# A change to a kernel

A Trainium2 kernel in raw Bass. Each change is traced through the code before it is run; then its result is given, and at the end why.

## The inputs

From the reference program:

~~~python
D_MODEL = 1024
BATCH = 1
SEQ = 512
DEPTH = 2
DEC_BATCH = 8
DEC_SEQ = 8
PAST_LEN = 1024
PAGE_SIZE = 128
MIX_WIDTH = D_MODEL
HEAD_DIM = 64
NSA_HEADS = 8
NSA_KV_HEADS = 2
NSA_GROUP = NSA_HEADS // NSA_KV_HEADS
NSA_WIDTH = NSA_HEADS * HEAD_DIM
KV_WIDTH = NSA_KV_HEADS * HEAD_DIM
CMP_STRIDE = 16
CMP_BLOCK = 2 * CMP_STRIDE
CMP_HIDDEN = 4 * HEAD_DIM
SLC_BLOCK = 64
SLC_TOP_N = 16
WINDOW = 512
SLC_QBLK = 64
WIN_QBLK = 128
FORCED_SCORE = 1.0e4
N_KV_SLOTS = 4
HG_WIDTH = MIX_WIDTH - NSA_WIDTH
HG_HEADS = 4
HG_DK = HG_WIDTH // HG_HEADS
HG_DV = HG_DK
HG_CHUNK = 32
D_FF = 4 * D_MODEL
ROPE_THETA = 10000.0
EPS = 1e-6
PROJ_SIZES = [NSA_WIDTH] + [KV_WIDTH] * 6 + [3 * NSA_HEADS] + [HG_WIDTH] * 4
IN_WIDTH = sum(PROJ_SIZES)
kernel_name = 'nsa_hgrn2_parallel_hybrid_step'
_drawn_inputs = setup_inputs
def setup_inputs(seed: int = 0) -> dict:
    key = jax.random.key(seed)
    ks = jax.random.split(key, 24)
    n_pages = PAST_LEN // PAGE_SIZE
    n_used = DEC_BATCH * n_pages
    n_pool = n_used + n_used // 4
    win_buf = min(WINDOW, PAST_LEN)
    def nrm(k, shape, scale):
        return scale * jax.random.normal(k, shape, jnp.float32)
    def gain(k, shape):
        return 1.0 + nrm(k, shape, 0.02)
    page_table = jax.random.permutation(ks[5], n_pool)[:n_used].reshape(DEC_BATCH, n_pages).astype(jnp.int32)
    return {
        'x_prompt': nrm(ks[0], (BATCH, SEQ, D_MODEL), 1.0),
        'x_sample': nrm(ks[1], (DEC_BATCH, DEC_SEQ, D_MODEL), 1.0),
        'cache_nsa_kv': nrm(ks[2], (DEPTH, n_pool, PAGE_SIZE, N_KV_SLOTS, NSA_KV_HEADS, HEAD_DIM), 1.0),
        'cache_win_kv': nrm(ks[3], (DEPTH, DEC_BATCH, win_buf, 2, NSA_KV_HEADS, HEAD_DIM), 1.0),
        'state_hgrn': nrm(ks[4], (DEPTH, DEC_BATCH, HG_HEADS, HG_DK, HG_DV), 0.5),
        'page_table': page_table,
        'attn_norm_g': gain(ks[6], (DEPTH, D_MODEL)),
        'w_in': nrm(ks[7], (DEPTH, D_MODEL, IN_WIDTH), D_MODEL ** -0.5),
        'q_norm_g': gain(ks[8], (DEPTH, HEAD_DIM)),
        'k_norm_g': gain(ks[9], (DEPTH, 3, HEAD_DIM)),
        'cmp_pos': nrm(ks[10], (DEPTH, 2, CMP_BLOCK, HEAD_DIM), 0.1),
        'cmp_w1': nrm(ks[11], (DEPTH, 2, CMP_BLOCK * HEAD_DIM, CMP_HIDDEN), (CMP_BLOCK * HEAD_DIM) ** -0.5),
        'cmp_b1': nrm(ks[12], (DEPTH, 2, CMP_HIDDEN), 0.01),
        'cmp_w2': nrm(ks[13], (DEPTH, 2, CMP_HIDDEN, HEAD_DIM), CMP_HIDDEN ** -0.5),
        'hg_lb_param': nrm(ks[14], (DEPTH, HG_WIDTH), 0.1),
        'hg_norm_g': gain(ks[15], (DEPTH, HG_DV)),
        'w_out': nrm(ks[16], (DEPTH, MIX_WIDTH, D_MODEL), MIX_WIDTH ** -0.5),
        'mlp_norm_g': gain(ks[17], (DEPTH, D_MODEL)),
        'w_up': nrm(ks[18], (DEPTH, D_MODEL, D_FF), D_MODEL ** -0.5),
        'w_down': nrm(ks[19], (DEPTH, D_FF, D_MODEL), D_FF ** -0.5),
    }
def setup_inputs(seed=0):
    import zlib
    import numpy as np
    out = dict(_drawn_inputs(seed))
    spreads = {}
    factors = {'q_norm_g': 8.0, 'k_norm_g': 3.837, 'cmp_b1': 8.0, 'hg_norm_g': 6.23, 'mlp_norm_g': 3.662}
    for name, (base, spread) in spreads.items():
        noise = np.random.default_rng([zlib.crc32(name.encode()), seed]).standard_normal(out[name].shape)
        drawn = base * np.exp(spread * noise) if base else spread * noise
        out[name] = jnp.asarray(drawn.astype(out[name].dtype))
    for name, factor in factors.items():
        out[name] = (out[name] * factor).astype(out[name].dtype)
    return out
~~~

## The kernel

This version passes the check below. Parts that the changes do not touch are left out, as marked.

~~~python
from contextlib import ExitStack
import numpy as np
import concourse.bass as bass
from concourse import mybir
F32 = mybir.dt.float32
F32R = mybir.dt.float32r
BF16 = mybir.dt.bfloat16
I32 = mybir.dt.int32
U32 = mybir.dt.uint32
ALU = mybir.AluOpType
ACT = mybir.ActivationFunctionType
AX = mybir.AxisListType.X
P = 128
DM = 1024
KC = DM // P
SEQ = 512
NB = 8
DT = 8
NS = NB * DT
N = SEQ + NS
HALF = N // 2
NT = SEQ // P
TT = NT + 1
DEPTH = 2
HD = 64
NH = 8
NKV = 2
# ... lines 28 to 31 left out
HH = 4
# ... lines 33 to 43 left out
SLOT = 4096
EPS = 1e-6
NEG = -1e30
C_Q, C_KV, C_WIN, C_HQ, C_HF, C_HI, C_HG, C_END = 0, 512, 1024, 1304, 1816, 2328, 2840, 3352
# ... lines 48 to 52 left out
    cols = []
# ... lines 54 to 78 left out
    rows = np.arange(P)
# ... lines 80 to 92 left out
    return np.concatenate(cols, axis=1)
# ... lines 94 to 96 left out
def build(nc, x_prompt, x_sample, cache_nsa_kv, cache_win_kv, state_hgrn, page_table,
# ... lines 98 to 101 left out
    with ExitStack() as ctx:
        def sb(name, cols, dt=F32):
# ... lines 104 to 106 left out
        def sem(name):
            if name not in sems:
                sems[name] = sem_scope.enter_context(nc.semaphore(name))
            return sems[name]
        lasting = {}
        def lasting_sem(name):
            if name not in lasting:
                lasting[name] = ctx.enter_context(nc.semaphore(name))
            return lasting[name]
        made = {}
        def step(eng, ins, name):
            made[name] = made.get(name, 0) + 1
            ins.then_inc(sem(name), 1)
            eng.wait_ge(sem(name), made[name])
        cst = sb("cst", CONSTANTS.shape[1])
        pages = ctx.enter_context(nc.sbuf_tensor("pages", [1, NB * NPG], I32))
        XT = sb("XT", KC * N)[:, :].rearrange("p (c n) -> p c n", c=KC)
        OT_ = sb("OT", KC * N)
        OT = OT_[:, :].rearrange("p (c n) -> p c n", c=KC)
        rstd = sb("rstd", N)
# ... lines 127 to 131 left out
        gain = sb("gain", 3 * HD)
        psum = ctx.enter_context(nc.psum_tensor("bank", [P, 8 * 512], F32))
        bank = [psum[:, i * 512:(i + 1) * 512] for i in range(8)]
        def cutter(tensor, start=0):
            at = [start]
            def cut(n):
                at[0] += n
                assert at[0] <= tensor.shape[1], at
                return tensor[:, at[0] - n:at[0]]
            return cut
        def const(name, rows=P):
            o, w = CONST_W[name]
            return cst[0:rows, o:o + w]
        ident, ones, ones64 = const("ident"), const("ones"), const("ones64")
# ... lines 146 to 149 left out
        def bc(ap, n):
            return ap.unsqueeze(2).to_broadcast([ap.shape[0], ap.shape[1], n])
# ... lines 152 to 180 stand in the diff
                                       (mlp_norm_g[l].rearrange("(c p) -> c p", p=P), KC, G_MLP),
                                       (hg_norm_g[l].rearrange("(c p) -> c p", p=P), 1, G_HG),
                                       (cmp_b1[l].rearrange("k (c p) -> (k c) p", p=P), 4, P_B1),
                                       (hg_lb_param[l].rearrange("(c p) -> c p", p=P), HH, P_LB)):
                        act.dma_start(rows[r + c0:r + c0 + w, :], src).then_inc(sem("rows_loaded"), 16)
                    for kv in range(NKV):
                        act.dma_start(rows[r + G_KC:r + G_KC + 1, kv * HD:(kv + 1) * HD], k_norm_g[l, 0:1, :]
                                      ).then_inc(sem("rows_loaded"), 16)
                act.wait_ge(sem("lb_centred"), 1)
# ... lines 190 to 224 stand in the diff
                step(dve, dve.tensor_copy(lbt[:, 0:8].rearrange("p (l c) -> p l c", l=DEPTH), turned[:, :, P_LB:NROW]),
                     "dve_done")
                step(dve, dve.tensor_tensor(lbt[:, 8:12], lbt[:, 0:4], lbt[:, 4:8], ALU.max), "dve_done")
                step(dve, dve.tensor_tensor(lbt[:, 16:20], lbt[:, 0:4], lbt[:, 8:12], ALU.subtract), "dve_done")
                step(dve, dve.tensor_tensor(lbt[:, 20:24], lbt[:, 4:8], lbt[:, 8:12], ALU.subtract), "lb_centred")
                dve.wait_ge(sem("lb_exp"), 1)
                step(dve, dve.tensor_tensor(lbt[:, 8:12], lbt[:, 16:20], lbt[:, 20:24], ALU.add), "dve_done")
                step(dve, dve.reciprocal(lbt[:, 12:16], lbt[:, 8:12]), "dve_done")
                step(dve, dve.tensor_tensor(lbt[:, 16:20], lbt[:, 16:20], lbt[:, 12:16], ALU.mult), "dve_done")
                step(dve, dve.tensor_tensor(lbt[:, 20:24], lbt[:, 20:24], lbt[:, 12:16], ALU.mult), "dve_done")
                step(dve, dve.tensor_tensor(lbt[:, 24:28], lbt[:, 16:20], lbt[:, 20:24], ALU.add), "dve_done")
                step(dve, dve.tensor_tensor(lbt[:, 24:28], lbt[:, 24:28], lbt[:, 16:20], ALU.subtract), "dve_done")
                step(dve, dve.tensor_scalar(lbt[:, 28:32], lbt[:, 24:28], -1.0, 1.0, ALU.mult, ALU.add), "dve_done")
                step(dve, dve.tensor_scalar(lbt[:, 32:36], lbt[:, 24:28], 1e-15, None, ALU.max), "dve_done")
# ... lines 239 to 243 left out
                    step(dve, dve.tensor_tensor(lbt[:, ln:ln + 4], lbt[:, ln:ln + 4], lbt[:, 8:12], ALU.add), "dve_done")
                dve.tensor_copy(par_all[:, 1, P_LBA:P_LBA + 4], lbt[:, 32:36])
                dve.tensor_copy(par_all[:, 1, P_OM:P_OM + 4], lbt[:, 28:32])
                dve.tensor_copy(par_all[:, 1, P_LNOM:P_LNOM + 4], lbt[:, 36:40])
# ... lines 248 to 270 stand in the diff
            if i >= 2:
# ... lines 272 to 278 stand in the diff
            wh, wl = S.granule(S.wh, i, w), S.granule(S.wl, i, w)
# ... lines 280 to 288 left out
        def first_products(pe, banks, S, i, w, done, counts, second_half=None, operand=None):
            wh, wl = S.granule(S.wh, i, w), S.granule(S.wl, i, w)
            ah, al = operand or (S.ah, S.al)
            for c in range(KC):
                pe.wait_ge(sem(done), counts(c))
                if second_half and c == KC // 2:
                    pe.wait_ge(sem(second_half), 1)
                for u in range(4):
                    out, cols, n = banks[u][:, 0:HALF], slice(u // 2 * P, (u // 2 + 1) * P), halves(u % 2)
                    pe.matmul(out, wh[:, c, cols], ah[:, c, n], start=(c == 0), stop=False)
                    pe.matmul(out, wh[:, c, cols], al[:, c, n], start=False, stop=False)
                    ins = pe.matmul(out, wl[:, c, cols], ah[:, c, n], start=False, stop=(c == KC - 1))
                    if c == KC - 1:
# ... lines 302 to 309 stand in the diff
            act.activation(sq[c % 2], XT[:, c, :], ACT.Square).then_inc(sem(name + "_squared"), 1)
# ... lines 311 to 315 left out
        def gained_hi(act, name, S, g, c):
            act.activation(S.ah[:, c, :], XT[:, c, :], ACT.Copy, scale=col(g + c)).then_inc(sem(name + "_hi"), 1)
# ... lines 318 to 337 left out
                def _(pool):
                    for a, b in zip(firsts, ends):
                        pool.sem_clear(range(a, b))
            made.clear()
        clear_semaphores()
# ... lines 343 to 349 stand in the diff
            kvw_tok = cut(TT * (512 + WINW)).rearrange("p (t c) -> p t c", t=TT)
            kv_tok = kvw_tok[:, :, 0:512]
            win_tok = kvw_tok[:, :, 512:512 + WINW]
            R_HI = TT * 512 + TT * WINW
            hi_tok = cut(TT * 512).rearrange("p (t c) -> p t c", t=TT)
            q_tok = cut(TT * 512).rearrange("p (t c) -> p t c", t=TT)
# ... lines 356 to 363 left out
            FT = [hf, hq, hg]
            TOK = ([(q_tok, C_Q + j * GW, GW, j) for j in range(2)] + [(kvw_tok, C_KV + j * GWX, GWX, j) for j in range(3)]
                   + [(hi_tok, C_HI + j * GW, GW, j) for j in range(2)])
            ktok = [kv_tok[:, :, 256:384], win_tok[:, :, 0:128]]
            G1 = ([(c + j * GW, GW) for j in range(2) for c in (C_HF, C_HQ, C_HG)]
                  + [(c, w) for _, c, w, _ in TOK])
            NG1F = 6
            NF = NG1F * 4
            NTOK = len(TOK) * TT
            HACT = 16
            PB = 6
            def units_before(i):
                return 4 * i if i <= NG1F else NF + TT * (i - NG1F)
            proj_scope = ExitStack()
# ... lines 378 to 393 stand in the diff
                    for i, g in enumerate((q_norm_g[bass.ds(l, 1)], k_norm_g[bass.ds(l, 1), 1], k_norm_g[bass.ds(l, 1), 2])):
                        sp.dma_start(gain[:, i * HD:(i + 1) * HD], g.to_broadcast([P, HD])).then_inc(sem("gain_loaded"), 16)
# ... lines 396 to 432 stand in the diff
                        pe.matmul(bank[0][:, HALF + t:HALF + t + 1], rstd[:, tok], ones[:, 0:1], start=True, stop=True)
# ... lines 434 to 440 stand in the diff
                                        halves(s)).then_inc(sem("p_done"), 1)
                    for n in range(NTOK):
# ... lines 443 to 449 stand in the diff
                        out = bank[2 + u % PB][:, 0:w]
                        for c in range(KC):
                            pe.matmul(out, S1.ah[:, c, tok], wh[:, c, :], start=(c == 0), stop=False)
                            pe.matmul(out, S1.ah[:, c, tok], wl[:, c, :], start=False, stop=False)
                            ins = pe.matmul(out, S1.al[:, c, tok], wh[:, c, :], start=False, stop=(c == KC - 1))
# ... lines 455 to 463 stand in the diff
                        square(act, "n1", sq1, c)
                    split_hi(act, S1, 1, G1[1][1], 0)
                    norm_logs(act, "n1")
                    act.activation(rstd[:, :], rstd[:, :], ACT.Exp, scale=-0.5).then_inc(sem("n1_rstd"), 1)
# ... lines 468 to 479 left out
                    def keep_tokens(n):
                        i, t = n // TT, n % TT
                        u = NF + n
                        dst, _, w, j = TOK[i]
# ... lines 484 to 515 left out
                    def keep_up_to(end):
                        for u in range(kept[0], end):
                            if u < NF:
                                keep_features(u)
                            else:
                                keep_tokens(u - NF)
                        kept[0] = max(kept[0], end)
# ... lines 523 to 546 left out
                    def decays(h):
                        k = h % 2
                        t0, t2, t3, t6 = tmp[k]
                        vec, done = sem(f"hg_vec{k}"), sem(f"hg_act{k}")
# ... lines 551 to 553 left out
                        act.activation(kd[:, h, :], kd[:, h, :], ACT.Exp).then_inc(done, 1)
                        act.activation(dec[:, h, :], dec[:, h, :], ACT.Exp).then_inc(done, 1)
# ... lines 556 to 558 left out
                    for h in (0, 2):
                        if h:
                            keep_up_to(NF)
# ... lines 562 to 574 stand in the diff
                        add_square(dve, "n1", sq1, c)
                    for x in (kv_tok, win_tok, q_tok):
                        dve.memset(x[NS:P, NT, :], 0.0)
                    dve.memset(qkr, 1.0).then_inc(sem("qk_cleared"), 1)
                    dve.wait_ge(sem("n1_rstd"), 1)
                    def magnitudes(h):
                        dve.wait_ge(sem("proj_kept"), NF // 2 if h < 2 else NF)
# ... lines 582 to 589 left out
                        step(dve, dve.tensor_scalar(t4, z, 0.0, col(P_LNOM + h), ALU.min, ALU.add), "dve_done")
# ... lines 591 to 596 left out
                        step(dve, dve.tensor_tensor(t4, t4, t0, ALU.subtract), "dve_done")
                        step(dve, dve.tensor_scalar(t0, t4, col(P_LBA + h), None, ALU.subtract), "dve_done")
                        step(dve, dve.scalar_tensor_tensor(t0, t0, -1.0, t0, ALU.mult, ALU.min), "dve_done")
# ... lines 600 to 608 left out
                        step(dve, dve.scalar_tensor_tensor(t4, t4, col(P_LBA + h), t0, ALU.max, ALU.add), "dve_done")
# ... lines 610 to 613 left out
                        step(dve, dve.tensor_copy(dec[:, h, 16:24], bs[:, :, DT - 1]), "dve_done")
# ... lines 615 to 622 left out
                        step(dve, dve.tensor_tensor(kd[:, h, :], hf[:, h, :], kd[:, h, :], ALU.mult), "dve_done")
# ... lines 624 to 626 left out
                    for h in (0, 2):
# ... lines 628 to 644 stand in the diff
            cut = cutter(OT_)
            VmS = cut(HH * 4 * P)[0:NS].rearrange("p (h j e) -> p h j e", h=HH, j=4)
# ... lines 647 to 653 stand in the diff
            def tokens_of(t):
                return slice(t * P, t * P + rows_of(t))
            with nc.Block() as block:
# ... lines 657 to 873 left out
                        step(dve, dve.tensor_scalar(s_out[s], bank[3][:, 0:P], m[:, 0:1], None, ALU.mult), "dve_done")
# ... lines 875 to 908 left out
                def _(pool):
                    for h in range(HH):
# ... lines 911 to 917 stand in the diff
            QT = cut(NG * N).rearrange("p (g n) -> p g n", g=NG)
            KT = cut(2 * N).rearrange("p (b n) -> p b n", b=2)
# ... lines 920 to 931 left out
            def turn_views(k, t):
                r = rows_of(t)
                n = NG if k < 2 else 2
                dst = (QN, QT, KT)[k][:, :, t * P:t * P + r]
# ... lines 936 to 938 left out
            NEXT = NCP + 2
# ... lines 940 to 948 stand in the diff
            VC = cut(4 * P).rearrange("p (a c) -> p a c", a=4)
# ... lines 950 to 984 left out
                def _(pool):
                    pool.memset(W2, 0.0).then_inc(sem("w2_cleared"), 1)
                    pool.wait_ge(sem("gate_made"), 1)
                    for n in range(NA):
                        t, b, g = AU[n]
                        w = (t + 1) * P
                        pool.wait_ge(sem("rsum_inverted"), n + 1)
                        for v in range(NKV):
                            x = probs[n % 4][:, v * 512:v * 512 + w]
                            c = 3 * (v * NG + g) + 1 + b
                            pool.tensor_scalar(x, x, rinv[:, 2 * n + v:2 * n + v + 1], gate[:, t, c:c + 1], ALU.mult, ALU.mult
                                               ).then_inc(sem("probs_scaled"), 1)
# ... lines 997 to 1099 left out
                    step(dve, dve.tensor_scalar(gate, gate, 1.0, None, ALU.add), "dve_done")
# ... lines 1101 to 1125 left out
                def _(sp):
                    for p in range(1, 4):
                        sp.wait_ge(sem("pt_done" if p == 1 else "ct_done"), 4 if p == 1 else 8 * (p - 1))
                        load_chunks(sp, p)
# ... lines 1130 to 1161 left out
                            pe.wait_ge(sem("x_kept"), w if w <= 2 else w - 1)
# ... lines 1163 to 1189 left out
                    pe.wait_ge(sem("x_kept"), len(CU))
# ... lines 1191 to 1229 left out
                        ins.then_inc(sem("x_kept"), 1)
# ... lines 1231 to 1272 left out
                        dve.wait_ge(sem("x_kept"), w + 1)
                        if w >= 2:
                            dve.wait_ge(sem("gelu_done"), w - 1)
                        step(dve, dve.tensor_tensor(c, x, x, ALU.mult), "dve_done")
                        step(dve, dve.tensor_scalar(c, c, float(G_B), float(G_A), ALU.mult, ALU.add), "dve_done")
                        step(dve, dve.tensor_tensor(c, c, x, ALU.mult), "dve_done")
# ... lines 1279 to 1295 left out
                    step(dve, dve.scalar_tensor_tensor(KCT, KCT, col(G_KC), ksq, ALU.mult, ALU.mult), "dve_done")
# ... lines 1297 to 1315 left out
            KD = cut(NKV * NCP)
# ... lines 1317 to 1323 stand in the diff
            kTb = [W1[1][:, i * 1536:(i + 1) * 1536] for i in range(2)]
# ... lines 1325 to 1337 left out
                def _(sp):
                    for b in (0, 2, 3):
                        load_past(sp, b)
# ... lines 1341 to 1426 left out
                        step(dve, dve.tensor_tensor(p4, s4, neg.unsqueeze(1).to_broadcast([P, NKV, NG, NCP]), ALU.add), "dve_done")
                        step(dve, dve.tensor_reduce(m[:, 0:8], p3, AX, ALU.max, negate=True), "dve_done")
# ... lines 1429 to 1434 left out
                        step(dve, dve.tensor_tensor(p3, p3, vis.to_broadcast([P, NH, NCP]), ALU.mult), "dve_done")
                        step(dve, dve.tensor_reduce(m[:, 8:16], p3, AX, ALU.add), "dve_done")
                        step(dve, dve.tensor_scalar(m[:, 8:16], m[:, 8:16], 1e-30, None, ALU.max), "dve_done")
# ... lines 1438 to 1466 left out
                    step(dve, dve.tensor_reduce(sm[:, 0:4], sc, AX, ALU.max, negate=True), "dve_done")
# ... lines 1468 to 1473 left out
                    step(dve, dve.tensor_reduce(gateR, gx.rearrange("p a h b -> p a b h"), AX, ALU.add), "dve_done")
                    dve.wait_ge(sem("s_exp"), 1)
                    step(dve, dve.tensor_reduce(sm[:, 4:8], pr, AX, ALU.add), "dve_done")
# ... lines 1477 to 1490 left out
                    step(dve, dve.tensor_reduce(sm[:, 12:16], it, AX, ALU.min), "dve_done")
                    step(dve, dve.tensor_tensor(vt, it, bc(sm[:, 12:16], 14), ALU.is_le), "dve_done")
                    step(dve, dve.tensor_tensor(vt, vt, ix, ALU.mult), "dve_done")
                    step(dve, dve.tensor_reduce(sm[:, 16:20], vt, AX, ALU.max), "dve_done")
                    step(dve, dve.tensor_tensor(vt, ix, bc(sm[:, 16:20], 14), ALU.is_equal), "dve_done")
# ... lines 1496 to 1526 left out
            with nc.Block() as block:
                @block.sync
                def _(sp):
                    for b in range(4, NB):
                        if b >= RING:
                            sp.wait_ge(sem("b_valued"), (b - RING) // 2 + 1)
                        load_past(sp, b)
                    sp.wait_ge(sem("b_valued"), 2)
                    for g in range(2):
                        load_out_granule(sp, RAW[:, g * KC * GWX:g * KC * GWX + KC * GW].rearrange("p (c n) -> p c n", c=KC), g,
                                         sem(f"m_w_raw{g}"))
# ... lines 1538 to 1633 left out
                def _(dve):
# ... lines 1635 to 1658 left out
                        step(dve, dve.tensor_tensor(c, c, gateR[:, a, 1:3], ALU.mult), "dve_done")
# ... lines 1660 to 1667 left out
                        step(dve, dve.tensor_tensor(oA[:, a, :], oA[:, a, :], o2[:, a, 0, :], ALU.add), "dve_done")
# ... lines 1669 to 1675 left out
                    for v in range(NKV):
# ... lines 1677 to 1685 stand in the diff
            sq2 = [sq2_[:, i * N:(i + 1) * N] for i in range(2)]
            relu = [sq2_[:, 2 * N + i * HALF:2 * N + (i + 1) * HALF] for i in range(4)]
            grown = [OT_[:, i * HALF:(i + 1) * HALF] for i in range(2)]
            G7 = [("out", 0, g) for g in range(4)]
            for q in range(4):
                G7 += [(kind, q, g) for kind in ("up", "down") for g in range(4)]
            U7 = [(kind, q, 2 * g + m, s, i) for i, (kind, q, g) in enumerate(G7) for m in range(2) for s in range(2)]
# ... lines 1693 to 1696 left out
            with nc.Block() as block:
                @block.sync
                def _(sp):
                    for i, (kind, q, g) in enumerate(G7):
                        cols = slice(g * GW, (g + 1) * GW)
                        if i == 2:
                            sp.wait_ge(sem("m_first_lo"), 1)
                        if kind == "out":
                            if i >= 2:
                                sp.wait_ge(sem("m_w_lo"), i - 1)
                                load_out_granule(sp, S7.granule(S7.raw, i, GW), g, S7.landed[i % 2])
                            continue
                        if kind == "up":
                            src = w_up[bass.ds(l, 1)].rearrange("o (c p) n -> p (o c) n", p=P)[
                                :, :, q * FQ + g * GW:q * FQ + (g + 1) * GW]
                        else:
# ... lines 1713 to 1724 stand in the diff
                    first_products(pe, bank[2:6], S7, 0, GW, "mix_lo", lambda c: c + 1, "m_w_lo", (UH, UL))
                    for u, (kind, q, m, s, i) in enumerate(U7):
                        if u < 4:
                            continue
                        if u == NOUT:
                            pe.wait_ge(sem("m_w_lo"), i + 1)
# ... lines 1731 to 1737 left out
                        pe.wait_ge(sem("m_w_lo"), i + 1)
# ... lines 1739 to 1747 left out
                        act.wait_ge(sem("m_done"), NOUT + 32 * q)
                    act.activation(UH[:, n % 16 // 2, halves(n % 2)], relu[n % 4], ACT.Copy).then_inc(sem("relu_hi"), 1)
                @block.scalar
                def _(act):
# ... lines 1752 to 1755 left out
                    for u, (kind, q, m, s, i) in enumerate(U7):
# ... lines 1757 to 1764 left out
                        if kind == "up":
                            act.wait_ge(sem("m_done"), u + 1)
# ... lines 1767 to 1772 left out
                            if n % 16 == 15:
# ... lines 1774 to 1779 stand in the diff
                    for c in range(KC):
# ... lines 1781 to 1783 left out
                    def relu_lo(n):
                        dve.wait_ge(sem("relu_hi"), n + 1)
                        x = (slice(None), n % 16 // 2, halves(n % 2))
                        dve.tensor_tensor(UL[x], relu[n % 4], UH[x].bitcast(F32), ALU.subtract).then_inc(sem("relu_lo"), 1)
                    for u, (kind, q, m, s, i) in enumerate(U7):
# ... lines 1789 to 1799 left out
                        else:
# ... lines 1801 to 1808 left out
                            else:
# ... lines 1810 to 1813 left out
                                                  ).then_inc(sem("m_added"), 1)
# ... lines 1815 to 1820 stand in the diff
        YU = [(t, q) for t in range(TT) for q in range(2)]
        xout = [ctx.enter_context(nc.sbuf_tensor(f"xout{i}", [P, SLOT], F32)) for i in range(2)]
        Y = [xout[0][:, :].rearrange("p (t c) -> p t c", t=NT), xout[1][:, 0:DM].rearrange("p (t c) -> p t c", t=1)]
        with nc.Block() as block:
            @block.tensor
            def _(pe):
                for u, (t, q) in enumerate(YU):
                    r = rows_of(t)
                    if u >= 8:
                        pe.wait_ge(sem("y_kept"), u - 7)
                    for c in range(4):
                        ins = pe.transpose(bank[u % 8][0:r, c * P:(c + 1) * P], XT[:, 4 * q + c, t * P:t * P + r], ident)
                    ins.then_inc(sem("y_turned"), 1)
            @block.vector
            def _(dve):
                for u, (t, q) in enumerate(YU):
                    r = rows_of(t)
                    dve.wait_ge(sem("y_turned"), u + 1)
                    dst = (Y[0][:, t] if t < NT else Y[1][0:NS, 0])[:, q * 512:(q + 1) * 512]
                    dve.tensor_copy(dst, bank[u % 8][0:r, :]).then_inc(sem("y_kept"), 1)
            @block.sync
            def _(sp):
                for t in range(NT):
                    sp.wait_ge(sem("y_kept"), 2 * t + 2)
                    sp.dma_start(y_prompt[0, t * P:(t + 1) * P, :], Y[0][:, t]).then_inc(sem("y_stored"), 16)
                sp.wait_ge(sem("y_kept"), 2 * TT)
                sp.dma_start(y_sample.rearrange("b t c -> (b t) c"), Y[1][0:NS, 0]).then_inc(sem("y_stored"), 16)
                sp.wait_ge(sem("y_stored"), 16 * TT)
# ... lines 1849 to 1853 left out
def kernel(**inputs):
# ... lines 1855 to 1858 left out
    for name in _INS + ['constants']:
        a = CONSTANTS if name == 'constants' else np.ascontiguousarray(inputs[name])
        arrays[f"in_{name}"] = a
        args.append(nc.dram_tensor(f"in_{name}", a.shape, mybir.dt.from_np(a.dtype), kind="ExternalInput").ap())
    for i, shape in enumerate(_OUTS):
        args.append(nc.dram_tensor(f"out_{i}", shape, F32, kind="ExternalOutput").ap())
# ... lines 1865 to 1867 left out
~~~

## The check

Each version is built for the chip and then run in the instruction-level simulator with its race detector on. The run must end, and the outputs must be finite and agree with the reference within bounds. A version can fail by a data race, a semaphore race, a deadlock, NaN or inf, wrong values, a read of memory that it has not written, or a refusal by the build. The simulator fills memory that was never written with NaN and refuses most reads of bytes that still belong to an earlier tile.

## Change 1, to the kernel above

~~~diff
--- before.py
+++ after.py
@@ -152,29 +152,54 @@
         GW = 256
         GWX = (C_HQ - C_KV) // 3
         RAW = sb("RAW", 2 * KC * GWX)
+        wx = []
+        def open_wx():
+            scope = ctx.enter_context(ExitStack())
+            wx.append((scope, scope.enter_context(nc.sbuf_tensor(f"WX{len(wx)}", [P, 2 * KC * GWX], F32R, side="right"))))
+        def wx_half(i, cols):
+            return wx[-1][1][:, i * KC * GWX:i * KC * GWX + cols]
+        open_wx()
         P_LB, NROW = P_LBA, P_LBA + HH
         def granule_of_projection(l, c, w):
             return w_in[l].rearrange("(c p) n -> p c n", p=P)[:, :, c:c + w]
-        def load_first_projections(sp, l):
-            for i, c in enumerate((C_HF, C_HQ)):
-                sp.dma_start(RAW[:, i * KC * GWX:i * KC * GWX + KC * GW].rearrange("p (c n) -> p c n", c=KC),
-                             granule_of_projection(l, c, GW)).then_inc(lasting_sem(f"p_w_raw{i}"), 16)
+        W0 = RAW[:, 0:KC * GW].rearrange("p (c n) -> p c n", c=KC)
+        def w0_part(i):
+            return wx_half(i, KC * GW).rearrange("p (c n) -> p c n", c=KC)
+        NG1 = 13
+        def load_first_projection(sp, l, i):
+            sp.dma_start(RAW[:, i * KC * GWX:i * KC * GWX + KC * GW].rearrange("p (c n) -> p c n", c=KC),
+                         granule_of_projection(l, (C_HF, C_HQ)[i], GW)).then_inc(lasting_sem(f"p_w_raw{i}"), 16)
+        def first_hi(act, l):
+            act.wait_ge(lasting_sem("p_w_raw0"), 16 * (l * ((NG1 + 1) // 2) + 1))
+            act.activation(w0_part(0), W0, ACT.Copy).then_inc(sem("w0_hi"), 1)
+        def first_lo(eng, chunks):
+            eng.wait_ge(sem("w0_hi"), 1)
+            eng.tensor_tensor(w0_part(1)[:, chunks], W0[:, chunks], w0_part(0)[:, chunks].bitcast(F32), ALU.subtract)
         setup_scope = ExitStack()
         lbt = setup_scope.enter_context(nc.sbuf_tensor("lbt", [P, 40], F32))
         xin = [setup_scope.enter_context(nc.sbuf_tensor(f"xin{i}", [P, SLOT], F32)) for i in range(2)]
         rows = OT_[0:DEPTH * NROW, 0:P]
+        def x_columns(u):
+            t = u // 2
+            return XT[:, u % 2 * 4:u % 2 * 4 + 4, t * P:(t + 1) * P]
+        def exp_ln_tables(act):
+            act.preload_act_table_set("natural_log_exp_and_others")
         with nc.Block() as block:
             @block.sync
             def _(sp):
-                sp.dma_start(xin[0][:, :].rearrange("p (t c) -> p t c", t=NT),
-                             x_prompt[0].rearrange("(t p) c -> p t c", p=P)).then_inc(sem("x_loaded"), 16)
+                sp.dma_start(cst[:, 0:2 * P], constants[:, 0:2 * P]).then_inc(sem("ident_loaded"), 16)
+                for t in range(NT):
+                    sp.dma_start(xin[0][:, t * DM:(t + 1) * DM], x_prompt[0, t * P:(t + 1) * P, :]).then_inc(sem("x_loaded"), 16)
                 sp.dma_start(xin[1][0:NS, 0:DM], x_sample.rearrange("b t c -> (b t) c")).then_inc(sem("x_loaded"), 16)
-                sp.dma_start(cst[:, :], constants).then_inc(sem("const_loaded"), 16)
-                load_first_projections(sp, 0)
+                load_first_projection(sp, 0, 0)
+                sp.dma_start(cst[:, 2 * P:], constants[:, 2 * P:]).then_inc(sem("const_loaded"), 16)
+                load_first_projection(sp, 0, 1)
                 sp.dma_start(pages[:, :], page_table.rearrange("(o a) b -> o (a b)", o=1)).then_inc(sem("pages_loaded"), 16)
                 sp.wait_ge(sem("pages_loaded"), 16)
+                sp.wait_ge(sem("const_loaded"), 16)
             @block.scalar
             def _(act):
+                exp_ln_tables(act)
                 for l in range(DEPTH):
                     r = l * NROW
                     for src, w, c0 in ((attn_norm_g[l].rearrange("(c p) -> c p", p=P), KC, G_ATTN),
@@ -190,35 +215,44 @@
                 act.activation(lbt[:, 16:24], lbt[:, 16:24], ACT.Exp).then_inc(sem("lb_exp"), 1)
                 act.wait_ge(sem("lb_ready"), 1)
                 act.activation(lbt[:, 32:40], lbt[:, 32:40], ACT.Ln).then_inc(sem("lb_ln"), 1)
+                for u in range(4, 8):
+                    act.wait_ge(sem("x_turned"), u + 1)
+                    act.activation(x_columns(u), bank[u % 4].rearrange("p (c n) -> p c n", c=4), ACT.Copy)
+                first_hi(act, 0)
+            @block.gpsimd
+            def _(pool):
+                first_lo(pool, slice(KC // 2, KC))
             @block.tensor
             def _(pe):
-                pe.wait_ge(sem("const_loaded"), 16)
-                pe.wait_ge(sem("x_loaded"), 32)
-                for c in range(KC):
-                    for t in range(NT):
-                        ins = pe.transpose(bank[c % 4][:, t * P:(t + 1) * P], xin[0][:, t * DM + c * P:t * DM + (c + 1) * P],
-                                           ident)
-                    ins.then_inc(sem("x_turned"), 1)
-                    if c >= 3 and c < KC - 1:
-                        pe.wait_ge(sem("x_kept"), c - 2)
+                pe.wait_ge(sem("ident_loaded"), 16)
+                def turn_x(t):
+                    pe.wait_ge(sem("x_loaded"), 16 * (t + 1))
+                    for u in (2 * t, 2 * t + 1):
+                        if u >= 4:
+                            pe.wait_ge(sem("x_kept"), u - 3)
+                        for c in range(4):
+                            ins = pe.transpose(bank[u % 4][:, c * P:(c + 1) * P],
+                                               xin[0][:, t * DM + (u % 2 * 4 + c) * P:t * DM + (u % 2 * 4 + c + 1) * P], ident)
+                        ins.then_inc(sem("x_turned"), 1)
+                turn_x(0)
+                turn_x(1)
+                pe.wait_ge(sem("rows_loaded"), 16 * 7 * DEPTH)
+                pe.transpose(bank[5][:, 0:DEPTH * NROW], rows, ident[0:DEPTH * NROW, 0:DEPTH * NROW]
+                             ).then_inc(sem("rows_turned"), 1)
+                turn_x(2)
+                turn_x(3)
+                pe.wait_ge(sem("x_loaded"), 16 * TT)
                 for c in range(KC):
                     ins = pe.transpose(bank[4][:, c * NS:(c + 1) * NS], xin[1][0:NS, c * P:(c + 1) * P], ident[0:NS, 0:NS])
                 ins.then_inc(sem("x_turned"), 1)
-                pe.wait_ge(sem("rows_loaded"), 16 * 7 * DEPTH)
-                pe.transpose(bank[5][:, 0:DEPTH * NROW], rows, ident[0:DEPTH * NROW, 0:DEPTH * NROW]
-                             ).then_inc(sem("rows_turned"), 1)
             @block.vector
             def _(dve):
                 dve.memset(eps, EPS)
                 dve.memset(one, 1.0)
-                dve.wait_ge(sem("const_loaded"), 16)
                 dve.memset(par_all[:, :, P_HB:40], 0.0).then_inc(sem("cleared"), 1)
-                for c in range(KC):
-                    dve.wait_ge(sem("x_turned"), c + 1)
-                    dve.tensor_copy(XT[:, c, 0:SEQ], bank[c % 4][:, :]).then_inc(sem("x_kept"), 1)
-                dve.wait_ge(sem("x_turned"), KC + 1)
-                dve.tensor_copy(XT[:, :, SEQ:N], bank[4][:, :].rearrange("p (c n) -> p c n", c=KC)
-                                ).then_inc(sem("x_kept"), 1)
+                for u in range(4):
+                    dve.wait_ge(sem("x_turned"), u + 1)
+                    dve.tensor_copy(x_columns(u), bank[u % 4].rearrange("p (c n) -> p c n", c=4)).then_inc(sem("x_kept"), 1)
                 dve.wait_ge(sem("rows_turned"), 1)
                 turned = bank[5][:, 0:DEPTH * NROW].rearrange("p (l c) -> p l c", l=DEPTH)
                 dve.tensor_copy(par_all[:, :, 0:P_LB], turned[:, :, 0:P_LB])
@@ -248,23 +282,27 @@
                 dve.memset(par_all[:, 0, P_LBA:P_LBA + 4], NEG)
                 dve.memset(par_all[:, 0, P_OM:P_OM + 4], 1.0)
                 dve.memset(par_all[:, 0, P_LNOM:P_LNOM + 4], 0.0)
+                dve.wait_ge(sem("x_turned"), 2 * NT + 1)
+                dve.tensor_copy(XT[:, :, SEQ:N], bank[4][:, :].rearrange("p (c n) -> p c n", c=KC))
+                first_lo(dve, slice(0, KC // 2))
         setup_scope.close()
         class Split:
-            def __init__(self, scope, name, l, landed, transfers):
+            def __init__(self, scope, name, l, landed, transfers, ready):
                 def tile(n, cols, dt):
                     return scope.enter_context(nc.sbuf_tensor(f"{name}{n}_{l}", [P, cols], dt))
                 self.name = name
                 self.landed, self.transfers = landed, transfers
                 self.raw = [RAW[:, i * KC * GWX:(i + 1) * KC * GWX] for i in range(2)]
-                self.wh = [tile(f"wh{i}", KC * GWX, F32R) for i in range(2)]
-                self.wl = [tile(f"wl{i}", KC * GWX, F32R) for i in range(2)]
+                self.wh, self.wl = ([wx_half(i, KC * GWX), tile(n, KC * GWX, F32R)]
+                                    for i, n in enumerate(("wh1", "wl1")))
+                self.ready = ready
                 self.ah = tile("ah", KC * N, F32R)[:, :].rearrange("p (c n) -> p c n", c=KC)
                 self.al = tile("al", KC * N, F32R)[:, :].rearrange("p (c n) -> p c n", c=KC)
             def granule(self, tiles, i, w):
                 return tiles[i % 2][:, 0:KC * w].rearrange("p (c n) -> p c n", c=KC)
         def load_granule(sp, S, i, src):
-            if i >= 2:
-                sp.wait_ge(sem(S.name + "w_lo"), i - 1)
+            if i >= 2 + S.ready:
+                sp.wait_ge(sem(S.name + "w_lo"), i - 1 - S.ready)
             sp.dma_start(S.granule(S.raw, i, src.shape[2]), src).then_inc(S.landed[i % 2], 16)
         def split_hi(act, S, i, w, used):
             act.wait_ge(S.landed[i % 2], 16 * S.transfers(i))
@@ -272,7 +310,7 @@
                 act.wait_ge(sem(S.name + "done"), used)
             act.activation(S.granule(S.wh, i, w), S.granule(S.raw, i, w), ACT.Copy).then_inc(sem(S.name + "w_hi"), 1)
         def split_lo(eng, S, i, w, chunks=slice(0, KC), name="w_lo"):
-            eng.wait_ge(sem(S.name + "w_hi"), i + 1)
+            eng.wait_ge(sem(S.name + "w_hi"), i + 1 - S.ready)
             eng.tensor_tensor(S.granule(S.wl, i, w)[:, chunks], S.granule(S.raw, i, w)[:, chunks],
                               S.granule(S.wh, i, w)[:, chunks].bitcast(F32), ALU.subtract).then_inc(sem(S.name + name), 1)
         def feature_product(pe, out, S, i, w, cols, ah, al, n, operand=None):
@@ -302,8 +340,6 @@
                         ins.then_inc(sem(S.name + "done"), 1)
         def halves(s):
             return slice(s * HALF, (s + 1) * HALF)
-        def exp_ln_tables(act):
-            act.preload_act_table_set("natural_log_exp_and_others")
         def square(act, name, sq, c):
             if c >= 2:
                 act.wait_ge(sem(name + "_added"), max(c - 2, 1))
@@ -343,7 +379,7 @@
         sem_scope.close()
         sems.clear()
         def layer(l):
-            R1_N, R2_N = 18392, 9280
+            R1_N, R2_N = 18392, 8960
             mix_scope = ExitStack()
             R1 = mix_scope.enter_context(nc.sbuf_tensor(f"R1_{l}", [P, R1_N], F32))
             cut = cutter(R1)
@@ -378,16 +414,22 @@
             cut = cutter(proj_scope.enter_context(nc.sbuf_tensor(f"qk_{l}", [P, 316], F32)))
             qkr, kn, rot = cut(60), cut(P), [cut(HD) for _ in range(2)]
             S1 = Split(proj_scope, "p_", l, [lasting_sem(f"p_w_raw{i}") for i in range(2)],
-                       lambda i: l * len(G1[i % 2::2]) + i // 2 + 1)
-            def rotate(pool, dst, src, ab, t, nh):
+                       lambda i: l * len(G1[i % 2::2]) + i // 2 + 1, 1)
+            assert len(G1) == NG1
+            def scaled(eng, done, dst, src, r, nh, g):
+                d, x = (y.rearrange("p (h d) -> p h d", d=HD) for y in (dst, src))
+                g_ = gain[:, g * HD:(g + 1) * HD].unsqueeze(1).to_broadcast([P, nh, HD])
+                step(eng, eng.tensor_tensor(d, x, bc(r, HD), ALU.mult), done)
+                step(eng, eng.tensor_tensor(d, d, g_, ALU.mult), done)
+            def rotate(eng, done, dst, src, ab, t, nh):
                 F = HD // 2
                 d, x = (y.rearrange("p (h d) -> p h d", d=HD) for y in (dst, src))
                 a, b = (y.rearrange("p (h f) -> p h f", f=F) for y in ab)
                 c_, s_ = (const(n)[:, t * F:(t + 1) * F].unsqueeze(1).to_broadcast([P, nh, F]) for n in ("cos", "sin"))
                 for lo, u, v, op in ((0, 0, F, ALU.subtract), (F, F, 0, ALU.add)):
-                    pool.tensor_tensor(a, x[:, :, u:u + F], c_, ALU.mult)
-                    step(pool, pool.tensor_tensor(b, x[:, :, v:v + F], s_, ALU.mult), "pool_done")
-                    step(pool, pool.tensor_tensor(d[:, :, lo:lo + F], a, b, op), "pool_done")
+                    eng.tensor_tensor(a, x[:, :, u:u + F], c_, ALU.mult)
+                    step(eng, eng.tensor_tensor(b, x[:, :, v:v + F], s_, ALU.mult), done)
+                    step(eng, eng.tensor_tensor(d[:, :, lo:lo + F], a, b, op), done)
             with nc.Block() as block:
                 @block.sync
                 def _(sp):
@@ -396,37 +438,20 @@
                     for i, (c, w) in enumerate(G1):
                         if i < 2:
                             continue
-                        if i == 2:
-                            sp.wait_ge(sem("p_first_lo"), 1)
                         load_granule(sp, S1, i, granule_of_projection(l, c, w))
                 @block.gpsimd
                 def _(pool):
-                    def scaled(dst, src, r, nh, g):
-                        d, x = (y.rearrange("p (h d) -> p h d", d=HD) for y in (dst, src))
-                        g_ = gain[:, g * HD:(g + 1) * HD].unsqueeze(1).to_broadcast([P, nh, HD])
-                        step(pool, pool.tensor_tensor(d, x, bc(r, HD), ALU.mult), "pool_done")
-                        step(pool, pool.tensor_tensor(d, d, g_, ALU.mult), "pool_done")
-                    def queries():
-                        pool.wait_ge(sem("q_rstd"), 2)
-                        for t in range(TT):
-                            scaled(q_tok[:, t], q_tok[:, t], qkr[:, t * NH:(t + 1) * NH], NH, 0)
-                    def keys(b):
-                        pool.wait_ge(sem("k_rstd"), 2 * b + 2)
-                        for t in range(TT):
-                            r0 = 40 + 10 * b + t * NKV
-                            scaled(kn, ktok[b][:, t], qkr[:, r0:r0 + NKV], NKV, 1 + b)
-                            rotate(pool, ktok[b][:, t], kn, rot, t, NKV)
                     for i, (c, w) in enumerate(G1):
-                        split_lo(pool, S1, i, w, slice(0 if i else KC // 2, KC))
+                        if i:
+                            split_lo(pool, S1, i, w)
                         if i == 10:
                             pool.wait_ge(sem("gain_loaded"), 48)
-                            queries()
-                        elif i >= 11:
-                            keys(i - 11)
+                            pool.wait_ge(sem("q_rstd"), 2)
+                            for t in range(TT):
+                                scaled(pool, "pool_done", q_tok[:, t], q_tok[:, t], qkr[:, t * NH:(t + 1) * NH], NH, 0)
                 @block.tensor
                 def _(pe):
-                    pe.wait_ge(sem("p_first_lo"), 1)
-                    first_products(pe, bank[2:6], S1, 0, GW, "n1_out", lambda c: c + 1, "p_w_lo")
+                    first_products(pe, bank[2:6], S1, 0, GW, "n1_out", lambda c: c + 1)
                     pe.wait_ge(sem("n1_added"), KC - 1)
                     for t in range(TT):
                         tok = slice(t * P, (t + 1) * P) if t < NT else slice(N - P, N)
@@ -434,7 +459,7 @@
                     norm_products(pe, "n1")
                     for u in range(4, NF):
                         i, m, s = u // 4, u // 2 % 2, u % 2
-                        pe.wait_ge(sem("p_w_lo"), i + 1)
+                        pe.wait_ge(sem("p_w_lo"), i)
                         if u >= PB:
                             pe.wait_ge(sem("proj_kept"), u - PB + 1)
                         feature_product(pe, bank[2 + u % PB][:, 0:HALF], S1, i, GW, slice(m * P, (m + 1) * P), S1.ah, S1.al,
@@ -443,7 +468,7 @@
                         u = NF + n
                         i, t = NG1F + n // TT, n % TT
                         w = G1[i][1]
-                        pe.wait_ge(sem("p_w_lo"), i + 1)
+                        pe.wait_ge(sem("p_w_lo"), i)
                         pe.wait_ge(sem("proj_kept"), u - PB + 1)
                         tok = slice(t * P, (t + 1) * P) if t < NT else slice(N - P, N)
                         wh, wl = S1.granule(S1.wh, i, w), S1.granule(S1.wl, i, w)
@@ -455,9 +480,7 @@
                         ins.then_inc(sem("p_done"), 1)
                 @block.scalar
                 def _(act):
-                    exp_ln_tables(act)
                     act.wait_ge(sem("par_set"), 1)
-                    split_hi(act, S1, 0, G1[0][1], 0)
                     for c in range(KC):
                         gained_hi(act, "n1", S1, G_ATTN, c)
                     for c in range(KC):
@@ -562,13 +585,12 @@
                         act.wait_ge(sem("proj_kept"), NF // 2 if h < 2 else NF)
                         for i, work in enumerate((sigmoids, forget, decays)):
                             for k in range(2):
-                                keep_up_to(NF // 2 + 2 * (2 * i + k + 1) if h == 0 else NF + 3 * (2 * i + k + 1))
+                                keep_up_to(((16, 18, 20, 22, 23, 24), (31, 33, 36, 38, 41, 43))[h // 2][2 * i + k])
                                 work(h + k)
                     keep_up_to(NF + NTOK)
                 @block.vector
                 def _(dve):
                     step(dve, dve.tensor_copy(par[:, :], par_all[:, bass.ds(l, 1), :].rearrange("p o c -> p (o c)")), "par_set")
-                    split_lo(dve, S1, 0, GW, slice(0, KC // 2), "first_lo")
                     for c in range(KC):
                         gained_lo(dve, "n1", S1, G_ATTN, c)
                     for c in range(1, KC):
@@ -628,17 +650,24 @@
                         for work in (magnitudes, logarithms, sums, factors):
                             work(h)
                             work(h + 1)
+                    dve.wait_ge(sem("gain_loaded"), 48)
+                    for b in range(2):
+                        dve.wait_ge(sem("k_rstd"), 2 * b + 2)
+                        for t in range(TT):
+                            r0 = 40 + 10 * b + t * NKV
+                            scaled(dve, "dve_done", kn, ktok[b][:, t], qkr[:, r0:r0 + NKV], NKV, 1 + b)
+                            rotate(dve, "dve_done", ktok[b][:, t], kn, rot, t, NKV)
             proj_scope.close()
             R2 = mix_scope.enter_context(nc.sbuf_tensor(f"R2_{l}", [P, R2_N], F32))
             HT_ = mix_scope.enter_context(nc.sbuf_tensor(f"HT_{l}", [P, KC * N], F32))
-            W1 = [RAW[:, 0:SLOT], mix_scope.enter_context(nc.sbuf_tensor(f"W1_1_{l}", [P, SLOT], F32))]
+            wx[-1][0].close()
+            W1 = [RAW[:, 0:SLOT], mix_scope.enter_context(nc.sbuf_tensor(f"W1_{l}", [P, SLOT], F32, side="right"))]
             NST = 2 * NCK
             cut = cutter(R2)
             S0 = cut(HH * NB * P).rearrange("p (h b e) -> p h b e", h=HH, b=NB)
             SR = cut(HH * NST * P).rearrange("p (h n e) -> p h n e", h=HH, n=NST)
             kds = cut(HH * P)[0:NS].rearrange("p (h e) -> p h e", h=HH)
             aTs = cut(HH * NS)[0:NS].rearrange("p (h n) -> p h n", h=HH)
-            rot_b = cut(NH * HD // 2)
             cut = cutter(HT_, TT * 512)
             aTm = [cut(HH * P).rearrange("p (h n) -> p h n", h=HH) for _ in range(2)]
             kdt, on = (cut(HH * P).rearrange("p (h e) -> p h e", h=HH) for _ in range(2))
@@ -647,7 +676,8 @@
             rot_a = cut(NH * HD // 2)
             cut = cutter(rstd)
             s_out = [cut(P) for _ in range(2)]
-            s_junk, hg_sum, s_sum = cut(P), cut(HH * NT), cut(2)
+            hg_sum, s_sum, rot_b = cut(HH * NT), cut(2), cut(NH * HD // 2)
+            s_junk = RAW[:, SLOT:SLOT + P]
             QR = HT_[:, 0:TT * 512].rearrange("p (t c) -> p t c", t=TT)
             SAMPLES = (2, 4)
             PROMPT = (0, 1, 3, 5)
@@ -911,7 +941,7 @@
                         pool.tensor_tensor(VmS[:, h], hi_tok[0:NS, NT, h * P:(h + 1) * P].unsqueeze(1).to_broadcast([NS, 4, P]),
                                            bc(const("batch", NS), P), ALU.mult).then_inc(sem("hg_apart"), 1)
                     for t in range(TT):
-                        rotate(pool, QR[:, t], q_tok[:, t], (rot_a, rot_b), t, NH)
+                        rotate(pool, "pool_done", QR[:, t], q_tok[:, t], (rot_a, rot_b), t, NH)
             OTN = OT[:, 0:NG, :]
             cut = cutter(R1, R_HG)
             QN = cut(NG * N).rearrange("p (g n) -> p g n", g=NG)
@@ -940,9 +970,11 @@
             WIDE = P + NEXT
             raw = [t.rearrange("p (r k c) -> p r k c", r=CST, k=2) for t in (HT_[:, 0:4096], R2[:, 0:4096])]
             cut = cutter(R2, 4096)
-            FT = [cut(NKV * 8 * WIDE) for _ in range(2)]
+            FT = [cut(NKV * 8 * WIDE)]
             cut = cutter(R1)
+            FT.append(cut(NKV * 8 * WIDE))
             GH = [cut(4 * WIDE) for _ in range(2)]
+            cut = cutter(rstd)
             ksq = cut(NCALL)
             cut = cutter(R1, R_HI + TT * 512)
             KCT, VCT = cut(NCALL), cut(NCALL)
@@ -1317,7 +1349,7 @@
             ssT = cut(NP_ * P).rearrange("p (a r) -> p a r", a=NP_)
             NC = NCS - 1
             RING = 7
-            slots = ([(R2, i * 3072, R2, i * 3072 + 2048) for i in range(3)] + [(W1[0], 0, W1[0], 2048)]
+            slots = ([(R2, 0, R2, 2048), (R2, 3072, R2, 5120), (R2, 6144, W1[0], 3072), (W1[0], 0, W1[0], 2048)]
                      + [(R1, 0, R1, 2048), (R1, R_HG, R1, R_HG + 2048), (HT_, KC * N - 2048, R1, R_HG + 3072)])
             pastKV = [s[:, o:o + NPG * 256].rearrange("p (j c) -> p j c", j=NPG) for s, o, _, _ in slots]
             winKV = [s[:, o:o + 4 * 256].rearrange("p (j c) -> p j c", j=4) for _, _, s, o in slots]
@@ -1677,9 +1709,10 @@
                         dve.tensor_copy(OTN[v * HD:(v + 1) * HD, :, SEQ:N].rearrange("p g (n t) -> p g n t", n=NB),
                                         bank[0][0:HD, :].rearrange("p (n v g t) -> p v g n t", n=NB, v=NKV, g=NG)[:, v])
             mix_scope.close()
+            open_wx()
             mlp_scope = ExitStack()
             S7 = Split(mlp_scope, "m_", l, [sem(f"m_w_raw{i}") for i in range(2)],
-                       lambda i: i // 2 + 1 + 2 * min(i // 2 + 1, 2))
+                       lambda i: i // 2 + 1 + 2 * min(i // 2 + 1, 2), 0)
             UH, UL = (mlp_scope.enter_context(nc.sbuf_tensor(n, [P, KC * N], F32R))[:, :].rearrange("p (c n) -> p c n", c=KC)
                       for n in (f"UH_{l}", f"UL_{l}"))
             sq2_ = mlp_scope.enter_context(nc.sbuf_tensor(f"sq2_{l}", [P, 4 * N], F32))
@@ -1713,12 +1746,15 @@
                             src = w_down[bass.ds(l, 1)].rearrange("o (c p) n -> p (o c) n", p=P)[:, KC * q:KC * (q + 1), cols]
                         load_granule(sp, S7, i, src)
                     if l + 1 < DEPTH:
-                        sp.wait_ge(sem("m_w_lo"), len(G7))
-                        load_first_projections(sp, l + 1)
+                        for i in range(2):
+                            sp.wait_ge(sem("m_w_lo"), len(G7) - 1 + i)
+                            load_first_projection(sp, l + 1, i)
                 @block.gpsimd
                 def _(pool):
                     for i in range(len(G7)):
                         split_lo(pool, S7, i, GW, slice(0 if i else KC // 2, KC))
+                    if l + 1 < DEPTH:
+                        first_lo(pool, slice(0, KC))
                 @block.tensor
                 def _(pe):
                     pe.wait_ge(sem("m_first_lo"), 1)
@@ -1774,6 +1810,9 @@
                                 relu_hi(act, n)
                         if u % 4 == 3 and i + 2 < len(G7):
                             split_hi(act, S7, i + 2, GW, u + 1)
+                    if l + 1 < DEPTH:
+                        act.wait_ge(sem("m_done"), len(U7) - 4)
+                        first_hi(act, l + 1)
                 @block.vector
                 def _(dve):
                     split_lo(dve, S7, 0, GW, slice(0, KC // 2), "first_lo")
@@ -1815,6 +1854,8 @@
                                 dve.wait_ge(sem("m_added"), RANK[u])
                                 dve.tensor_tensor(x, x, grown[n % 2], ALU.add).then_inc(sem("m_grown"), 1)
             mlp_scope.close()
+            if l + 1 == DEPTH:
+                wx[-1][0].close()
             clear_semaphores()
         for l in range(DEPTH):
             layer(l)
~~~

### Trace

1. The hunks, in order.
   - Setup helpers: a right-side F32R tensor `WX`, `w0_part`, `load_first_projection`, `first_hi`, `first_lo`, `x_columns`.
   - Setup sync: `x_prompt` becomes four transfers on `x_loaded`, `x_sample` a fifth; constants split over `ident_loaded` and `const_loaded`.
   - Setup scalar, pool, PE and vector: table preload, banks 0-3 evacuated by two engines, rows turned between tiles, granule 0 split.
   - `Split` and loaders: `ready`, and halves of `WX` as `wh[0]`/`wl[0]`.
   - Projection: `p_w_lo` counts shifted by one, key work moved from pool to vector, new `keep_up_to` schedule.
   - Mixer: `R2_N` 8960, `W1` right side, `rot_b` and `ksq` in `rstd`, `s_junk` in RAW, `FT[1]` in R1, new `slots`.
   - MLP: `open_wx()`, next layer's granule 0 loaded and split, `WX` closed after the last layer.

2. `WX`. GWX = (1304-512)//3 = 264, so a half is 2112 columns and RAW has 4224. `w0_part(0)` takes 2048 columns of half 0, the same layout as `granule(S.wh, 0, 256)`; `w0_part(1)` matches `wl[0]`. Copy writes F32R, and the subtraction reads it bitcast as F32. In setup, DVE writes chunks 0-3 and pool chunks 4-7, both after `w0_hi` = 1. The consumer PE is in a later block. These writes carry no increment, but the earlier `par_all` copies also pass their results over that block's end uncounted.

3. Does `ready` = 1 shift every count? Sync loads i=2 at once; W0's readers were in the preceding block. For i=3 it waits `p_w_lo` >= 1, which is pool's split of granule 1. For i=12 it waits 10, which covers granules 1 to 10. `split_lo` at i=1 waits `w_hi` >= 1, at i=12 it waits 12. PE at granule i waits i. Each count names its own granule, so the shifted waits agree.

4. Does the lasting semaphore agree? Even granules of G1 number 7. Layer 0 waits 16; layer 1 waits 16*(7+1) = 128, which is seven loads plus the new one. The load of half 0 for layer 1 waits `m_w_lo` >= 35 of 36, after granule 34's low part; half 1 waits 36. `first_hi` waits `m_done` >= 144-4 = 140, after granule 34's products, so `wh[0]` and `wl[0]` are free. Pool follows through `w0_hi`. Closed by the 140.

5. Setup banks. For u=4..7 PE waits `x_kept` >= 1..4, all from DVE. ACT then evacuates u=4..7 and no later transpose in that block reuses banks 0-3. Bank 4 holds the sample, bank 5 the rows. Is there a cycle? DVE evacuates u=0..3, then waits for `rows_turned`, which PE issues after `turn_x(1)` and needs only `rows_loaded` 224. ACT waits on `lb_centred` and `lb_ready` from DVE, then takes u=4..7. Nothing waits backwards.

6. The input transfers deserve their own count. Sync issues, without a wait between them, `sp.dma_start(xin[0][:, t * DM:...]).then_inc(sem("x_loaded"), 16)` for t=0..3 and then the sample on the same semaphore. PE runs `pe.wait_ge(sem("x_loaded"), 16 * (t + 1))`. At t=0 the wait is 16 while up to 80 can arrive. The removed code waited only for the full sum, 32 of two transfers.

7. Can those waits be met by other increments? The Trainium skill's DMA page, under why a DMA increments by 16, states that each SDMA engine posts its own +1 after its share lands, and that with two DMAs in flight on one semaphore a wait for 16·(k+1) can pass before DMA k has landed, because DMA k+1's early engines fill the count. With transfers 0 and 1, fifteen engines of transfer 0 plus one from transfer 1 make 16. Does one queue help? The same page says completion is not FIFO per issuing engine. No other wait separates the transposes of `xin[0][:, 0:1024]` from the transfer: `ident_loaded` covers only constants. Waits for 32, 48 and 64 have the same form; only 80 is the full sum. The visible weight loaders use one semaphore per slot (`p_w_raw0`, `p_w_raw1`), each reload gated on the previous contents being split, so they avoid this.

8. The other split semaphores. `ident_loaded` and `const_loaded` have one transfer each, waited in full; `rows_loaded` is waited at 16*7*2, its total.

9. Key work on DVE. `scaled` steps after each product; `rotate` issues `a` unstepped, then steps `b`, whose completion on a strict FIFO engine follows `a`. Pool now touches `q_tok`, DVE `ktok`, `kn` and `rot`: disjoint. `gain_loaded` 48 is the full sum, and DVE now waits for it itself. The evacuation table ends at `NF`=24 for h=0 and 43 for h=2, followed by `keep_up_to(NF + NTOK)`.

10. Mixer buffers. `rstd` has 576 columns: 256+16+2+256 = 530. `s_junk` is RAW 4096:4224, exactly the tail beyond `W1[0]`. R2: the old `FT` pair filled 9280-4096 = 5184, so one is 2592 and WIDE is 162. `FT[1]` and `GH` now end at 2592+1296 = 3888, within the 3960 columns of `kvw_tok`. Whether `FT[1]` is written before the last read of `kv_tok` is decided by left-out lines. Slot 2 takes R2 6144:8192 and RAW 3072:4096, disjoint from slot 3's RAW 0:3072.

11. Weighing. Granule splitting, counts and banks agree. The `FT[1]` placement is open but unshown. The partial waits on `x_loaded` stand in the first block, and their ambiguity exists on every schedule where several transfers are in flight; the data exposure follows from it. The forecast is a semaphore race at the first wait for 16, the residual chance being that same-queue increments count as ordered.

Verdict before the run: it fails with a semaphore race (chance of passing: 40 in 100).

### Result

The version failed with a semaphore race.

~~~text
SemaphoreRace: PE (I-103) waits for semaphore $101 x_loaded >= 16, which can be met by SP (I-53) (incremented it to 16) and also by SP (I-57) (incremented it to 80): on hardware the wait may pass after either.
~~~

## Trying a fix

Steps 6 and 7 found this fault: PE's first wait for `x_loaded` >= 16 can be met by SP (I-53), reaching 16, or by SP (I-57), reaching 80. A repair can give each of the five transfers its own semaphore, keeping tile-by-tile turning; waiting for 80 would lose that.

~~~diff
--- before.py
+++ after.py
@@ -190,6 +190,6 @@
                 sp.dma_start(cst[:, 0:2 * P], constants[:, 0:2 * P]).then_inc(sem("ident_loaded"), 16)
                 for t in range(NT):
-                    sp.dma_start(xin[0][:, t * DM:(t + 1) * DM], x_prompt[0, t * P:(t + 1) * P, :]).then_inc(sem("x_loaded"), 16)
-                sp.dma_start(xin[1][0:NS, 0:DM], x_sample.rearrange("b t c -> (b t) c")).then_inc(sem("x_loaded"), 16)
+                    sp.dma_start(xin[0][:, t * DM:(t + 1) * DM], x_prompt[0, t * P:(t + 1) * P, :]).then_inc(sem(f"x_loaded{t}"), 16)
+                sp.dma_start(xin[1][0:NS, 0:DM], x_sample.rearrange("b t c -> (b t) c")).then_inc(sem(f"x_loaded{NT}"), 16)
                 load_first_projection(sp, 0, 0)
                 sp.dma_start(cst[:, 2 * P:], constants[:, 2 * P:]).then_inc(sem("const_loaded"), 16)
@@ -227,5 +227,5 @@
                 pe.wait_ge(sem("ident_loaded"), 16)
                 def turn_x(t):
-                    pe.wait_ge(sem("x_loaded"), 16 * (t + 1))
+                    pe.wait_ge(sem(f"x_loaded{t}"), 16)
                     for u in (2 * t, 2 * t + 1):
                         if u >= 4:
@@ -242,5 +242,5 @@
                 turn_x(2)
                 turn_x(3)
-                pe.wait_ge(sem("x_loaded"), 16 * TT)
+                pe.wait_ge(sem(f"x_loaded{NT}"), 16)
                 for c in range(KC):
                     ins = pe.transpose(bank[4][:, c * NS:(c + 1) * NS], xin[1][0:NS, c * P:(c + 1) * P], ident[0:NS, 0:NS])
~~~

Each of the five semaphores gets one transfer of 16, and PE waits for its full 16 before reading that tile or the sample. No other transfer can fill the count. Four more semaphores are live in setup and closed with its scope. The larger risk is a hidden fault: `FT[1]` over `kv_tok` in R1, or the new contents of `rstd` and RAW, rest on left-out lines. The shifted granule counts agree. Chance of passing: 70 in 100.

The patched version gave wrong values.

~~~text
output 0 (1, 512, 1024): relative error 1.093e-05 (under 2e-2 is asked for); farthest at (0, 462, 538): 58.58872604370117 for 58.591285705566406
output 1 (8, 8, 1024): relative error 2.066e-01 (under 2e-2 is asked for); farthest at (2, 3, 40): -23.225683212280273 for -48.83497619628906
output 2 (2, 1, 512, 4, 2, 64): relative error 6.091e-06 (under 2e-2 is asked for); farthest at (1, 0, 406, 2, 1, 1): 2.6565027236938477 for 2.6560842990875244
output 3 (2, 1, 512, 2, 2, 64): relative error 5.815e-06 (under 2e-2 is asked for); farthest at (0, 0, 346, 0, 0, 33): -1.6171441078186035 for -1.6175434589385986
output 4 (2, 1, 4, 128, 128): relative error 9.422e-06 (under 2e-2 is asked for); farthest at (1, 0, 3, 99, 27): 2.422322988510132 for 2.4223649501800537
[cut]
~~~

### A second try, on top of the first

The semaphore race is gone; the values it hid now show. Prompt outputs 0, 2, 3 and 4 agree; sample output 1 is off by 2.066e-01, and the list is cut. Step 10 left the placement in R1 open. A row of `kvw_tok` is 512+280 = 792 columns, so sample tile `NT` = 4 holds R1 3168:3960. The old `GH` ended at 1296. After `FT.append` takes 0:2592, `GH` takes 2592:3888 and overwrites that tile. The decode slot `(R1, 0, R1, 2048)` ends at 3072, so the tile is likely still read in decode, in left-out lines. A repair must end all scratch in R1 by 3168. R2 has 4096+2592 = 6688 to 8960 free, where the old `FT[1]` stood; `GH` needs 1296 there, and `FT[1]` stays at R1 0:2592.

~~~diff
--- before.py
+++ after.py
@@ -972,7 +972,7 @@
             cut = cutter(R2, 4096)
             FT = [cut(NKV * 8 * WIDE)]
+            GH = [cut(4 * WIDE) for _ in range(2)]
             cut = cutter(R1)
             FT.append(cut(NKV * 8 * WIDE))
-            GH = [cut(4 * WIDE) for _ in range(2)]
             cut = cutter(rstd)
             ksq = cut(NCALL)
~~~

`GH` now takes R2 6688:7984, inside 8960 and beside `FT[0]`, while the scratch cut from the start of R1 ends at 2592, below the sample tile at 3168. The region belonged to the old `FT[1]`, so it should be free in this phase. The risks are a left-out use of that part of R2 while `GH` lives, and a second sample-only fault, for instance in the new `rstd` contents or slot 2. The exact overlap with the sample tile outweighs both. Chance of passing: 82 in 100.

The patched version passed the check.

The run confirms both repairs together: separate semaphores cure the race, and moving `GH` restores the sample values; the first part alone gave wrong values, the second was not run alone, and the patched version was not run on a chip. Tile-by-tile turning and `R2_N` = 8960 stay. That decode reads tile `NT` is a guess at left-out lines. "must end all scratch in R1 by 3168" is false: `KCT` and `VCT` start at `R_HI + TT * 512`, above that tile.

## Why change 1 failed

The deciding rule is in the Trainium skill's DMA page: each SDMA engine posts its own +1, and completion is not FIFO per issuing engine, so only a count that needs every increment of a transfer shows that it has landed. The kernel before the change also shared one semaphore, but its single wait was for the sum of both transfers. A chip would be exposed too: PE could transpose columns of `xin[0]` that have not landed. That harm was not run.

The runs bear out a second fault. Scratch cut at a fixed start of a shared tensor must avoid every column whose value is still to be read; fitting inside the tensor is not enough. Before the change, `GH` covered only rows of `kvw_tok` for prompt tiles 0 and 1. Semaphores cannot save a value that is overwritten in order before its reader comes, so such a fault shows as wrong values and no race.

The trace in hindsight. Steps 6 and 7 decided the first fault. Its message settles the residual doubt of step 11, that same-queue increments might count as ordered.

Step 10 came near the second fault and missed it. It found that `FT[1]` and `GH` fit within the 3960 columns of `kvw_tok`, and asked about the last reader only for `FT[1]`. The patched version keeps `FT[1]` at the start of R1 and passes with `GH` moved. Dividing 3960 by `TT` would have shown that `GH` newly reached the sample tile, whose readers were the ones to look for.

To carry over. When one DMA is cut into several so that work can start early, check whether they still share a semaphore: any wait below the sum of all transfers in flight on it can be met by the wrong transfer, even when one queue issues them all. When scratch moves into a tensor that holds other views, check which rows it newly covers and who still reads them, and not just whether it fits.
